# A change to a kernel

A Trainium2 kernel in raw Bass. Each change is traced through the code before it is run; then its result is given, and at the end why.

## The inputs

From the reference program:

~~~python
D_MODEL = 1024
BATCH = 1
SEQ = 512
DEPTH = 1
D_MIX = 2 * D_MODEL
SSD_INNER = D_MIX // 2
SSD_HEAD_DIM = 64
SSD_HEADS = SSD_INNER // SSD_HEAD_DIM
SSD_GROUPS = 2
SSD_HEADS_PER_GROUP = SSD_HEADS // SSD_GROUPS
SSD_STATE = 128
CONV_WIDTH = 4
CONV_DIM = SSD_INNER + 2 * SSD_GROUPS * SSD_STATE
CHUNK = 128
POOL_WINDOWS = (2, 4, 8, 16)
POOL_WIDTH = D_MIX - SSD_INNER
POOL_GROUP_DIM = POOL_WIDTH // len(POOL_WINDOWS)
IN_PROJ_DIM = SSD_INNER + CONV_DIM + SSD_HEADS + POOL_WIDTH
MEM_LEN = 256
XATTN_HEADS = 4
XATTN_HEAD_DIM = D_MODEL // XATTN_HEADS
D_FF = int(math.ceil((8 * D_MODEL / 3) / 256) * 256)
EPS = 1e-6
DEPTH_2 = 2
CHUNK_2 = 64
Q_BLOCK = 128
N_MIXERS = 2
HEAD_DIM = 128
N_MEM = 256
MEM_HEADS = 4
MEM_WIDTH = MEM_HEADS * HEAD_DIM
MIX_WIDTH = 2 * D_MODEL
CONV_WIDTH_2 = MIX_WIDTH - MEM_WIDTH
CONV_KERNEL = 31
ATT_HEADS = (MIX_WIDTH - MEM_WIDTH) // HEAD_DIM
ATT_WIDTH = ATT_HEADS * HEAD_DIM
IDX_HEADS = 8
IDX_DIM = 64
TOPK_MAX = 256
NEG = -1e30
def setup_inputs(seed=0):
    out = dict(first_inputs(seed))
    for name, value in second_inputs(seed + 1).items():
        if name != "x":
            out[name + "_2"] = value
    return out
def setup_inputs(seed=0):
    import zlib
    import numpy as np
    out = dict(_drawn_inputs(seed))
    spreads = {}
    factors = {'conv_b': 2.897,
     'd_skip': 5.67,
     'ssd_norm': 4.102,
     'pool_scale': 4.26,
     'xattn_norm': 8.0,
     'mem_norm': 8.0,
     'ffn_norm': 3.824,
     'mem_2': 3.003,
     'mem_ln_g_2': 8.0,
     'mem_ln_b_2': 8.0,
     'a_conv_b_2': 8.0,
     'a_ln_g_2': 5.576,
     'a_ln_b_2': 8.0,
     'a_w_mkv_2': 3.614,
     'a_post_b_2': 4.059,
     'b_w_mkv_2': 4.921,
     'b_post_b_2': 5.681}
    for name, (base, spread) in spreads.items():
        noise = np.random.default_rng([zlib.crc32(name.encode()), seed]).standard_normal(out[name].shape)
        drawn = base * np.exp(spread * noise) if base else spread * noise
        out[name] = __import__('jax').numpy.asarray(drawn.astype(out[name].dtype))
    for name, factor in factors.items():
        out[name] = (out[name] * factor).astype(out[name].dtype)
    return out
~~~

## The kernel

This version passes the check below. Parts that the changes do not touch are left out, as marked.

~~~python
from contextlib import ExitStack
import numpy as np
import concourse.bass as bass
from concourse import mybir
ALU = mybir.AluOpType
ACT = mybir.ActivationFunctionType
AX = mybir.AxisListType
F32 = mybir.dt.float32
F32R = mybir.dt.float32r
P = 128
D = 1024
DT = D // P
T = 512
# ... lines 14 to 16 left out
KT = 8
# ... lines 18 to 49 left out
    at, n = {}, 0
    for name, size in sizes:
        at[name] = n
# ... lines 53 to 76 left out
UNITS = [x for s in SLOT_UNITS for x in s]
# ... lines 78 to 86 left out
TASKS, N_TASKS = plan(
# ... lines 88 to 91 left out
    + [("mem2", 4), ("stat2", 1)]
    + [("s1_0", 2), ("s1_1", 2)] + [t for m in range(TT) for t in [(f"pT1_{m}", 2)] + ([(f"s1_{m + 2}", 2)] if m < TT - 2 else [])]
# ... lines 94 to 100 stand in the diff
        more = min((4 if j % 2 == 0 else 3) if j >= 4 else 0, len(CONV_POOL) * TAPS - n)
        plan_.append(range(n, n + more))
        n += more
    assert n == len(CONV_POOL) * TAPS
    return plan_
TAPS_AFTER = taps_after()
# ... lines 107 to 112 stand in the diff
    for i in range(N_TASKS):
        if i == TASKS["stat4"] + 1:
# ... lines 115 to 119 left out
        if i == CONV_FROM:
            CONV_BEFORE.extend(uses[2:])
# ... lines 122 to 130 stand in the diff
                    uses[q] += 1
        BANK.append(b)
# ... lines 133 to 135 left out
PARAM_SETS = [
# ... lines 137 to 139 left out
    [("mem_ln_g", "mem_ln_g_2", 8), ("mem_ln_b", "mem_ln_b_2", 8), ("a_conv_b", "a_conv_b_2", 12),
     ("a_ln_g", "a_ln_g_2", 12), ("a_ln_b", "a_ln_b_2", 12), ("a_post_g", "a_post_g_2", 8),
     ("a_post_b", "a_post_b_2", 8), ("b_post_g", "b_post_g_2", 8), ("b_post_b", "b_post_b_2", 8)],
] + [[(f"a_conv_w{i}", "a_conv_w_2", 124)] for i in range(3)]
SET_ROWS = [sum(r for _, _, r in s) for s in PARAM_SETS]
COL = {}
# ... lines 146 to 148 left out
        COL[_n] = _c
        _c += _r
N_COLS = _c
def program(nc, A, out):
    with ExitStack() as ctx:
        def sem(name):
            return ctx.enter_context(nc.semaphore(name))
        top = [nc.sbuf_base + 31 & ~31]
        ctx.enter_context(nc.sbuf_tensor("sbuf_map", [P, (nc.sbuf_usable_end - top[0]) // 4 - 16], F32))
        end = nc.sbuf_usable_end
        def at(name, shape, offset, dt=F32):
            return nc.alloc_sbuf_tensor_at(name, shape, dt, offset=offset)
# ... lines 161 to 165 left out
        KB = 1024
        hT = at("hT", [P, DT, T], region(16 * KB))
# ... lines 168 to 171 left out
        x_hi = at("x_hi", [P, DT, T], rX, F32R)
        x_lo = at("x_lo", [P, DT, T], region(16 * KB), F32R)
        rY = region(48 * KB)
# ... lines 175 to 179 left out
        rK = region(16 * KB)
# ... lines 181 to 187 left out
        ones = at("ones", [P, P], region(512))
        tri = at("tri", [P, P], region(512))
        cols = at("cols", [P, N_COLS], region(4 * N_COLS))
        eps = at("eps", [P, 2], region(8))
        bc = at("bc", [P, 3, HEADS], region(192))
        rSm = region(1856)
        rN = rS + 32 * KB
        rstd = at("rstd", [P, T], rN)
        mean = at("mean", [P, T], rN + 2 * KB)
# ... lines 197 to 284 left out
        isc = at("isc", [P, 9 * P], rY + 43 * KB)
        wi = at("wi", [P, TT, IH], rY + 43 * KB + 36 * P)
        m8 = at("m8", [P, 8], rY + 43 * KB + 36 * P + 128)
        dist = at("dist", [P, T], rN)
        rring = at("rring", [P, 2, T], rN + 2 * KB)
        pB2 = [at(f"pB2_{i}", [P, T], o) for i, o in enumerate((rN + 2 * KB, rN + 4 * KB, rN + 6 * KB, rY + 34 * KB))]
        pB = at("pB", [P, 4, T], rK)
        pTB = at("pTB", [P, TT, 4 * P], rY + 24 * KB)
        y0_hi = at("y0_hi", [P, 4, T], rY, F32R)
        y0_lo = at("y0_lo", [P, 4, T], rM, F32R)
        ym_hi = at("ym_hi", [P, MH_, T], rM + 8 * KB, F32R)
        ym_lo = at("ym_lo", [P, MH_, T], rK + 8 * KB, F32R)
# ... lines 297 to 302 stand in the diff
        def p_unit(u, i):
# ... lines 304 to 311 left out
        def a_parts(k):
            if k >= AH:
                return ya_hi[:, k - 8, :], ya_lo[:, k - AH, :]
            return (ya0_hi[:, k, :], ya_lo[:, 4 + k, :]) if k < 4 else (x_hi[:, k - 4, :], x_lo[:, k - 4, :])
# ... lines 316 to 322 left out
        t_bank = ctx.enter_context(nc.psum_tensor("t_bank", [P, 4, T], F32))
# ... lines 324 to 333 left out
        t_ready = sem("t_ready")
        t_free = [sem(f"t_free{i}") for i in range(4)]
        const_ready = sem("const_ready")
        dve_chain, act_chain, pool_chain = sem("dve_chain"), sem("act_chain"), sem("pool_chain")
        cols_ready = sem("cols_ready")
        mem1_sq, mem1_n, m1_hi, m1_lo = sem("mem1_sq"), sem("mem1_n"), sem("m1_hi"), sem("m1_lo")
        h_tile = sem("h_tile")
# ... lines 341 to 361 stand in the diff
        q_ready, mx_ready, e_ready, p_ready, pT_ready = sem("q_ready"), sem("mx_ready"), sem("e_ready"), sem("p_ready"), sem("pT_ready")
        o_hi, o_lo = sem("o_hi"), sem("o_lo")
        mem2_n, m2_hi, m2_lo, mvar = sem("mem2_n"), sem("m2_hi"), sem("m2_lo"), sem("mvar")
# ... lines 365 to 372 stand in the diff
        qm_ready, gate_ready = sem("qm_ready"), sem("gate_ready")
# ... lines 374 to 376 left out
        cn_ready, cs_ready, yf_ready, yf_hi, yf_lo = sem("cn_ready"), sem("cs_ready"), sem("yf_ready"), sem("yf_hi"), sem("yf_lo")
# ... lines 378 to 384 stand in the diff
        col = {n: (lambda c: (lambda k: cols[:, c + k:c + k + 1]))(c) for n, c in COL.items()}
        def w_cols(name, c0, k0=0):
            w = A[name][0]
            return lambda c: w[k0 * P:(k0 + KT) * P, bass.ds(c0 + c, WC)].rearrange("(k p) c -> p k c", p=P)
        def load_params(queue, s0, s1, done):
            for s in range(s0, s1):
                r = 0
                for name, arr, n in PARAM_SETS[s]:
                    if len(A[arr].shape) == 1:
                        v = A[arr].rearrange("(r c) -> r c", c=P)
                    elif len(A[arr].shape) == 2:
                        v = A[arr].rearrange("a (r c) -> (a r) c", c=P)
# ... lines 397 to 400 left out
                    queue.dma_start(p_rows[r:r + n, s, :], v).then_inc(done, 16)
# ... lines 402 to 404 left out
        def _(sp):
            def slot_free(j):
                sp.wait_ge(w_split, j - 1)
            def load(j, par, src, kt=KT, c=(0, WC)):
                h = kt // 2
                for a, b in ((0, h), (h, kt)):
                    sp.dma_start(w_raw[:, par, a:b, c[0]:c[1]], src[:, a:b, :]).then_inc(w_loaded[par], 16)
# ... lines 412 to 425 left out
            for m in range(TT):
                sp.dma_start(x_nat[:, m, :], A["x"][0][m * P:(m + 1) * P, :]).then_inc(in_x[m], 16)
# ... lines 428 to 435 left out
            sp.dma_start(mem1[:], A["mem"][0].rearrange("(m p) d -> p m d", p=P)).then_inc(in_mem1, 16)
            load_params(sp, 1, 5, in_small[1])
            for i, n in enumerate(("dt_bias", "a_log", "d_skip")):
                sp.dma_start(bc[:, i, :], A[n][0].partition_broadcast(P)).then_inc(in_bc, 16)
# ... lines 440 to 445 left out
            def broadcast_decays(c):
                src = acs_rows[c].rearrange("(k i) q -> k i q", i=2).partition_broadcast(P)
                dst = decays(c)
                for h in range(2):
                    sp.dma_start(dst[:, 4 * h:4 * h + 4], src[:, 4 * h:4 * h + 4]).then_inc(in_abc[c], 16)
            stream(JOBS["z"], 1, w_cols("w_in", Z0))
            sp.wait_ge(acs_moved, 1)
            sp.dma_start(acs_rows.rearrange("c h q -> h c q"), acsT[0:HEADS, :].rearrange("h (c q) -> h c q", c=CHUNKS)).then_inc(acs_out, 16)
            stream(JOBS["z"] + 1, 1, w_cols("w_in", Z0 + WC))
            sp.wait_ge(acs_out, 16)
# ... lines 456 to 461 left out
            sp.wait_ge(w_used, JOBS["z"] + 4)
            broadcast_decays(1)
            stream(JOBS["wo_pool"] + 1, 1, w_cols("w_out_mix", WC, 8))
            sp.wait_ge(t_ready, TASKS["ydiag0"] + 2)
            broadcast_decays(2)
            stream(JOBS["wo_pool"] + 2, 1, w_cols("w_out_mix", 2 * WC, 8))
            sp.wait_ge(y_ready, 2)
# ... lines 469 to 471 left out
            sp.wait_ge(y_ready, CHUNKS)
            sp.dma_start(mem2[:], A["mem_2"][0].rearrange("(m p) d -> p m d", p=P)).then_inc(in_mem2, 16)
# ... lines 474 to 478 left out
            sp.wait_ge(kv_ready, 1)
            sp.wait_ge(t_ready, TASKS[f"s1_{TT - 1}"] + 2)
            sp.dma_start(k_m[0][:], k_t[:]).then_inc(kv_moved, 16)
            sp.dma_start(v_m[0][:], v_t[:]).then_inc(kv_moved, 16)
            f0 = 0
            for c, n in enumerate(FF_CHUNKS):
                gu = A["w_gate_up"][0].rearrange("(k p) c -> p k c", p=P)
                base = JOBS[f"gu{c}"]
                with sp.Fori(0, n // 2) as t:
                    for i in range(2):
                        par = (base + i) % 2
                        slot_free(t * 2 + (base + i))
                        for h in range(2):
                            src = gu[:, :, bass.ds(t * (2 * P) + (h * D_FF + (f0 + i) * P), P)]
                            sp.dma_start(w_raw[:, par, :, h * P:(h + 1) * P], src).then_inc(w_loaded[par], 16)
# ... lines 494 to 504 left out
            with sp.Fori(0, GLU_1 // 2) as t:
                for i in range(2):
                    par = (base + i) % 2
                    slot_free(t * 2 + (base + i))
                    for h in range(2):
                        sp.dma_start(w_raw[:, par, :, h * P:(h + 1) * P], aw[:, :, bass.ds(t * (2 * P) + (h * CW + i * P), P)]).then_inc(w_loaded[par], 16)
            stream(JOBS["a_qm"], 2, w_cols("a_w_in_2", 2 * CW))
            for i in range(GLU_1, CT_):
                j = JOBS["a_glu2"] + i - GLU_1
                slot_free(j)
                for h in range(2):
                    c = h * CW + i * P
                    sp.dma_start(w_raw[:, j % 2, :, h * P:(h + 1) * P], aw[:, :, c:c + P]).then_inc(w_loaded[j % 2], 16)
# ... lines 518 to 520 left out
            def out_halves(base, w):
                for i in range(4):
                    j = base + i
                    slot_free(j)
                    for h, r0 in enumerate((AH, 0)):
                        src = w[r0 * P:(r0 + 4) * P, i * WC:(i + 1) * WC].rearrange("(k p) c -> p k c", p=P)
                        sp.dma_start(w_raw[:, j % 2, 4 * h:4 * h + 4, :], src).then_inc(w_loaded[j % 2], 16)
# ... lines 528 to 530 left out
            bw = A["b_w_in_2"][0].rearrange("(k p) c -> p k c", p=P)
            j = JOBS["b_k"]
            slot_free(j)
            for n, (c0, src, w) in enumerate(((0, int(o[1]), P), (P, int(o[4]), ID), (P + ID, int(o[4]), ID))):
                sp.dma_start(w_raw[:, j % 2, :, c0:c0 + w], bw[:, :, src:src + w]).then_inc(w_loaded[j % 2], 16)
            j = JOBS["b_v"]
            slot_free(j)
            for n, (c0, src, w) in enumerate(((0, int(o[2]), P), (P, int(o[5]), IH))):
                sp.dma_start(w_raw[:, j % 2, :, c0:c0 + w], bw[:, :, src:src + w]).then_inc(w_loaded[j % 2], 16)
            stream(JOBS["b_qi"], 2, w_cols("b_w_in_2", int(o[3])))
            stream(JOBS["b_qm"], 2, w_cols("b_w_in_2", int(o[6])))
            stream(JOBS["b_q"], 6, w_cols("b_w_in_2", 0))
            stream(JOBS["b_gate"], 2, w_cols("b_w_in_2", int(o[7]) + AH * P))
# ... lines 544 to 552 stand in the diff
        @block.gpsimd
        def _(pool):
            pool_n = [0]
            def link(ins):
                pool_n[0] += 1
                ins.then_inc(pool_chain, 1)
                pool.wait_ge(pool_chain, pool_n[0])
# ... lines 560 to 562 left out
            link(nc.gpsimd.memset(ones[:], 1.0))
            link(nc.gpsimd.affine_select(out=tri[:], in_=ones[:], compare_op=ALU.is_ge, fill=0.0, base=0,
# ... lines 565 to 571 left out
            nc.gpsimd.memset(eps[:, 1:2], LN_EPS).then_inc(const_ready, 1)
            def split(par):
                nc.gpsimd.tensor_scalar(w_hi[:, par], w_raw[:, par], 1.0, 0.0, ALU.mult, ALU.add).then_inc(pool_chain, 1)
# ... lines 575 to 585 left out
            def front_hi(dst, src):
                pool_n[0] += 1
                nc.gpsimd.tensor_scalar(dst, src, 1.0, 0.0, ALU.mult, ALU.add).then_inc(pool_chain, 1)
                pool.wait_ge(pool_chain, pool_n[0])
            for j, (kind, i) in enumerate(FRONT):
# ... lines 591 to 597 left out
                if j in KV_BY_ACT:
                    pool.wait_ge(kv_rounded, KV_BY_ACT.index(j) + 1)
# ... lines 600 to 623 left out
            def tap(n):
# ... lines 625 to 629 left out
                if k in (1, 3):
                    if k == 1 and n > TAPS:
                        pool.wait_ge(pconv_done, n // TAPS)
                    nc.gpsimd.tensor_tensor(acc_k[:], prod[(n - 1) % 4][:], p[:], ALU.add).then_inc(tap_chain, 2)
                    return
                pool.wait_ge(tap_chain, n - 1)
                nc.gpsimd.tensor_tensor(acc_k[:], acc_k[:], p[:], ALU.add).then_inc(tap_chain, 1)
                if k == TAPS - 1:
                    pool.wait_ge(tap_chain, n + 1)
                    nc.gpsimd.tensor_tensor(hc[:, tile, HP:HP + T], pacc[0][:], pacc[1][:], ALU.add).then_inc(pconv_done, 1)
# ... lines 640 to 650 left out
                    job(t * 2 + i, i, t * 32 + 32, t * 2 + (i - 1))
            pool.wait_ge(mm_o, TT)
# ... lines 653 to 659 stand in the diff
            job(odd + 1, 1, 32 * (odd // 2) + 32, odd)
            with pool.Fori(odd // 2 + 1, N_JOBS // 2) as t:
# ... lines 662 to 667 stand in the diff
                pe.wait_ge(w_split, j + 1)
                if free is not None:
                    pe.wait_ge(g_free[par], free)
            def products_T(par, hi, lo, kt=KT, n=T, k0=0, x0=0, pair=None, w=None, between=None):
                pair = par if pair is None else pair
                wh, wl = (w_hi[:, par], w_lo[:, par]) if w is None else w
                for f in range(2):
                    for k in range(kt):
                        ws = slice(f * P, (f + 1) * P)
                        for q, (ww, xx) in enumerate(((wh, hi), (wh, lo), (wl, hi))):
                            xk = xx(x0 + k) if callable(xx) else xx[:, x0 + k, 0:n]
                            last = nc.tensor.matmul(g_bank[:, 2 * pair + f, 0:n], ww[:, k0 + k, ws], xk,
                                                    start=(k == 0 and q == 0), stop=(k == kt - 1 and q == 2))
                        if between is not None:
                            between(f * kt + k)
                return last
# ... lines 684 to 703 left out
            def jobs(base, n, work):
                def one(j, par, free):
                    slot(j, par, free)
                    work(par).then_inc(w_used, 1)
                if base < 2 or n < 4:
                    for i in range(n):
                        j = base + i
                        one(j, j % 2, j // 2 if j >= 2 else None)
                    return
                with pe.Fori(0, n // 2) as t:
                    for i in range(2):
                        one(t * 2 + (base + i), (base + i) % 2, t + (base + i) // 2)
                for i in range(n // 2 * 2, n):
                    one(base + i, (base + i) % 2, (base + i) // 2)
            def bank(i):
                if BEFORE[i]:
                    pe.wait_ge(t_free[BANK[i]], BEFORE[i])
                return t_bank[:, BANK[i], :]
# ... lines 722 to 731 left out
            def squares_sum(i, nth):
                b = bank(i)
                pe.wait_ge(sq_used, nth * (DT - 1))
                nc.tensor.matmul(b, ones[:], sq_sum[:], start=True, stop=True).then_inc(t_ready, 1)
# ... lines 736 to 738 left out
            nc.tensor.transpose(bank(TASKS["params0"])[:, 0:n], p_rows[0:n, 0, :], ident[0:n, 0:n]).then_inc(t_ready, 1)
# ... lines 740 to 745 left out
            def params_1():
                pe.wait_ge(in_small[1], 16 * sum(len(s) for s in PARAM_SETS[1:]))
# ... lines 748 to 753 left out
                nc.tensor.transpose(bank(TASKS["params1"] + 1)[:, 0:n], p_rows[0:n, 4, :], ident[0:n, 0:n]).then_inc(t_ready, 1)
# ... lines 755 to 785 left out
            for j, (kind, i) in enumerate(FRONT):
# ... lines 787 to 791 left out
                if i == 0 and kind == "xbc":
                    for k in range(KT):
# ... lines 794 to 797 left out
                        pe.wait_ge(nlo_ready, k + 1)
# ... lines 799 to 808 left out
                if kind == "kv1k":
                    products_T(j % 2, m_hi, m_lo, n=MEM, w=wts).then_inc(w_used, 1)
                elif kind == "kv1v":
                    products_nat(j % 2, m_hi, m_lo, MT, w=wts).then_inc(w_used, 1)
                else:
                    if i == 1:
                        products_T(j % 2, x_hi, x_lo, w=wts, between=turns).then_inc(w_used, 1)
                    else:
                        products_T(j % 2, x_hi, x_lo, w=wts).then_inc(w_used, 1)
# ... lines 818 to 865 left out
            for c in range(CHUNKS):
# ... lines 867 to 872 left out
                if c:
                    pe.wait_ge(prev_ready, c)
# ... lines 875 to 894 left out
            products_as_ready(JOBS["wo_ssd"], x_hi, x_lo, lambda k: pe.wait_ge(ys_lo, 8 * (CHUNKS - 1) + k + 1))
# ... lines 896 to 904 left out
            products_as_ready(JOBS["q1"], y_hi, y_lo, lambda k: pe.wait_ge(nlo_ready, DT + k + 1))
# ... lines 906 to 908 left out
            pe.wait_ge(v1_ready, 4)
# ... lines 910 to 944 left out
            products_as_ready(JOBS["gu0"], x_hi, x_lo, lambda k: pe.wait_ge(nlo_ready, 2 * DT + k + 1))
# ... lines 946 to 957 left out
            products_as_ready(JOBS["a_glu"], x_hi, x_lo, lambda k: pe.wait_ge(nlo_ready, 3 * DT + k + 1))
# ... lines 959 to 1000 left out
            for n, k in enumerate(CONV_POOL + CONV_DVE):
                if n >= len(CONV_POOL):
                    pe.wait_ge(conv_done, n - len(CONV_POOL) + 1)
# ... lines 1004 to 1007 left out
            def out_first(base, parts, lo0):
# ... lines 1009 to 1011 left out
                for k in range(KT):
                    pe.wait_ge(yf_lo, lo0 + k + 1)
                    for f in range(2):
                        ws = slice(f * P, (f + 1) * P)
                        for q, (ww, xx) in enumerate(((w_hi, hi), (w_hi, lo), (w_lo, hi))):
# ... lines 1017 to 1019 left out
                jobs(base + 1, 3, lambda par: products_T(par, hi, lo))
            out_first(JOBS["a_out"], a_parts, 0)
            products_as_ready(JOBS["a_out"] + 4, x_hi, x_lo, lambda k: pe.wait_ge(yf_lo, 8 + k + 1))
            def last_output_jobs(base, name, layer):
                ln, h0 = TASKS[f"ln_{name}"], 48 + 16 * layer + 8
                jobs(base + 5, 1, lambda par: products_T(par, x_hi, x_lo))
                b = bank(ln)
                pe.wait_ge(h_done, h0 + 2)
# ... lines 1028 to 1044 stand in the diff
                last.then_inc(t_ready, 1)
                b = bank(ln + 3)
                pe.wait_ge(ln_var, layer + 1)
# ... lines 1048 to 1053 stand in the diff
                    last = nc.tensor.matmul(b[:, m * P:(m + 1) * P], ltok[:, 2, m:m + 1].to_broadcast([P, P]), ident[:], start=True, stop=True)
                last.then_inc(t_ready, 1)
            last_output_jobs(JOBS["a_out"], "a", 0)
            products_as_ready(JOBS["b_k"], x_hi, x_lo, lambda k: pe.wait_ge(nlo_ready, 4 * DT + k + 1))
            jobs(JOBS["b_v"], 1, lambda par: products_nat(par, x_hi, x_lo, TT, n=P + IH))
            def indexer(g):
                for i in range(4 * g, 4 * g + 4):
# ... lines 1061 to 1063 left out
                    b = bank(TASKS[f"idx{g}"] + i % 4)
# ... lines 1065 to 1074 left out
            def logits(u):
                qb, hg = UNITS[u]
                per = 4 // logit_banks(u)
                pe.wait_ge(b_in, 3 + 2 * (hg + 1))
# ... lines 1079 to 1086 left out
            def values(u):
                qb = UNITS[u][0]
                b = bank(TASKS[f"bV{u}"])
                pe.wait_ge(uT_ready, sum(UNITS[x][0] + 1 for x in range(u + 1)))
# ... lines 1091 to 1118 left out
            products_as_ready(JOBS["b_out"] + 4, x_hi, x_lo, lambda k: pe.wait_ge(yf_lo, 24 + k + 1))
# ... lines 1120 to 1126 stand in the diff
                last.then_inc(t_ready, 1)
        @block.scalar
        def _(act):
            def copy(o, i, scale=1.0):
                return nc.scalar.activation(o, i, ACT.Copy, scale=scale)
            def ready(i):
                act.wait_ge(t_ready, i + 1)
                return t_bank[:, BANK[i], :]
# ... lines 1135 to 1137 left out
            def link(ins):
                act_n[0] += 1
                ins.then_inc(act_chain, 1)
                act.wait_ge(act_chain, act_n[0])
# ... lines 1142 to 1154 left out
            nc.scalar.activation(mstat[:, 12:16], mstat[:, 8:12], ACT.Sqrt, bias=eps[:, 0:1], scale=1.0 / D).then_inc(x_std, 1)
# ... lines 1156 to 1162 left out
            for k in range(DT):
                b = ready(TASKS["xn"] + k)
                copy(x_hi[:, k, :], b, col["mix_norm"](k)).then_inc(nhi_ready, 1)
# ... lines 1166 to 1169 left out
            nc.scalar.activation(mstat[:, 2:4], mstat[:, 0:2], ACT.Sqrt, bias=eps[:, 0:1], scale=1.0 / D).then_inc(mem1_sq, 1)
            def params_and_memory():
# ... lines 1172 to 1182 left out
                for i in range(4):
                    b = ready(TASKS["mem1"] + i)
                    for kk in range(2):
                        k = 2 * i + kk
                        copy(m_hi[:, k, :], b[:, kk * MEM:(kk + 1) * MEM], col["mem_norm"](k)).then_inc(m1_hi, 1)
                for k in range(DT):
                    i = TASKS["x"] + k
                    b = ready(i)
                    copy(hT[:, k, :], b).then_inc(h_tile, 1)
                    act.wait_ge(h_tile, k + 1)
                    act.nop().then_inc(t_free[BANK[i]], 1)
            def kv_round(j):
                if j in KV_BY_ACT:
                    act.wait_ge(w_loaded[j % 2], 32 * (j // 2 + 1))
                    nc.scalar.activation(kv_hi[KV_AT.index(j) % 2][:], w_raw[:, j % 2], ACT.Copy).then_inc(kv_rounded, 1)
# ... lines 1198 to 1201 left out
            def v1_evac(i):
# ... lines 1203 to 1206 left out
                act.nop().then_inc(v1_ready, 1)
# ... lines 1208 to 1275 left out
            act.wait_ge(ac_ready, 1)
            nc.scalar.activation(eacs[:], acs[:], ACT.Exp)
            nc.scalar.activation(dtd[:], dtd[:], ACT.Exp)
            nc.scalar.activation(cdec[:], cdec[:], ACT.Exp).then_inc(ac_exp, 1)
# ... lines 1280 to 1363 left out
            def exps1(m):
# ... lines 1365 to 1367 left out
                for q in range(2):
                    i = TASKS[f"s1_{m}"] + q
                    b = ready(i)
                    for s in range(2):
                        h = 2 * q + s
                        last = nc.scalar.activation(pr[:, m % 2, h, :], b[:, s * MEM:(s + 1) * MEM], ACT.Exp,
                                                    bias=sst[:, m, 1, h:h + 1], scale=1.0 / 16, accum_out=sst[:, m, 2, h:h + 1])
# ... lines 1375 to 1411 left out
            for k in range(DT):
# ... lines 1413 to 1415 left out
                copy(x_hi[:, k, :], b).then_inc(nhi_ready, 1)
# ... lines 1417 to 1440 left out
            def glu_sigmoid(j, i):
                act.wait_ge(w_used, j + 1)
                nc.scalar.activation(nring[:, i % 2, :], g_bank[:, 2 * (j % 2) + 1, :], ACT.Sigmoid).then_inc(glu_s, 1)
# ... lines 1444 to 1474 left out
            def mem_late(layer, n):
                if n < 8 and n % 2 == 0:
# ... lines 1477 to 1480 left out
                    for q in range(2):
                        i = TASKS[f"ms{layer}_{m}"] + q
                        b = ready(i)
                        for s in range(2):
                            h = 2 * q + s
                            last = nc.scalar.activation(prm[:, h, :], b[:, s * MEM:(s + 1) * MEM], ACT.Exp,
                                                        bias=mst[:, 4 * layer + m, 1, h:h + 1], scale=float(P) ** -0.5,
# ... lines 1488 to 1525 left out
            for k in range(CT_):
# ... lines 1527 to 1529 left out
                nc.scalar.activation(sqa[k % len(sqa)], hc[:, k, HP:HP + T], ACT.Square).then_inc(csq_ready, 1)
# ... lines 1531 to 1540 left out
            for k in range(CT_):
# ... lines 1542 to 1544 left out
                nc.scalar.activation(hc[:, k, HP:HP + T], hc[:, k, HP:HP + T], ACT.Silu, bias=col["a_ln_b"](k),
                                     scale=col["a_ln_g"](k)).then_inc(cs_ready, 1)
# ... lines 1547 to 1550 left out
            def layer_norm(name, layer, last_norm):
                ln = TASKS[f"ln_{name}"]
                for k in range(DT):
# ... lines 1554 to 1573 stand in the diff
            copy(kB[:], g_bank[:, 2 * (j % 2), :])
            link(copy(kiT[:], g_bank[:, 2 * (j % 2) + 1, :]))
# ... lines 1576 to 1610 left out
            def values(u):
                qb, hg = UNITS[u]
# ... lines 1613 to 1661 left out
                    mem_late(1, n + 1)
            act.wait_ge(w_used, JOBS["b_gate"] + 8)
# ... lines 1664 to 1673 stand in the diff
        def _(dve):
            v = nc.vector
            chain = [0]
            def link(ins, behind=0):
                ins.then_inc(dve_chain, 1)
                chain[0] = chain[0] + 1
                dve.wait_ge(dve_chain, chain[0] - behind)
            def done(ins, *signals):
                link(ins)
                for s in signals:
                    dve.nop().then_inc(s, 1)
            def ready(i):
                dve.wait_ge(t_ready, i + 1)
                return t_bank[:, BANK[i], :]
# ... lines 1688 to 1723 left out
            for k in range(DT):
                r = TASKS["xn"] + k
                b = ready(r)
                dve.wait_ge(nhi_ready, k + 1)
# ... lines 1728 to 1811 left out
            dve.wait_ge(ac_exp, 1)
# ... lines 1813 to 1820 left out
            def chunk_inputs(c):
# ... lines 1822 to 1827 left out
                ins.then_inc(xdt_ready, 1)
# ... lines 1829 to 2009 left out
            def final_lo(k):
                dve.wait_ge(nhi_ready, 3 * DT + k + 1)
# ... lines 2012 to 2016 left out
            for k in range(DT):
                dve.wait_ge(t_free[N4_BANK[k]], N4_BEFORE[k])
                v.scalar_tensor_tensor(t_bank[:, N4_BANK[k], :], hT[:, k, :], col["final_norm"](k), r4, ALU.mult, ALU.mult).then_inc(nt_ready, 1)
# ... lines 2020 to 2024 left out
            def gated(tile, i):
                par = (JOBS["a_glu"] + i) % 2
                dve.wait_ge(glu_s, tile + 1)
# ... lines 2028 to 2058 left out
            def mem_max(layer, m):
# ... lines 2060 to 2063 left out
                v.tensor_scalar(mst[:, 4 * layer + m, 1, :], mst[:, 4 * layer + m, 0, :], -float(P) ** -0.5, None, ALU.mult).then_inc(mm_max, 1)
# ... lines 2065 to 2091 left out
            for k in range(CT_):
                c = hc[:, k, HP:HP + T]
                v.tensor_tensor(c, c, mean[:], ALU.subtract).then_inc(cent_ready, 1)
# ... lines 2095 to 2129 left out
            for k in range(CT_ + 2):
                if k < CT_:
                    c = hc[:, k, HP:HP + T]
                    v.tensor_tensor(c, c, rstd[:], ALU.mult).then_inc(cn_ready, 1)
# ... lines 2134 to 2143 left out
            def layer_norm(name, layer, gain, bias, last_norm):
                ln, base = TASKS[f"ln_{name}"], JOBS[f"{name}_out"]
                sums = [t_bank[:, q, :] for q, _ in LN_SUMS[f"ln_{name}"]]
                def centre(k0, k1):
                    for k in range(k0, k1):
                        v.scalar_tensor_tensor(hT[:, k, :], ready(ln), -1.0 / (2 * P), hT[:, k, :], ALU.mult, ALU.add).then_inc(ln_cent, 1)
                def add_up(k0, k1):
                    for k in range(k0, k1):
                        dve.wait_ge(ln_cent, DT * layer + k + 1)
                        dve.wait_ge(ln_sq, DT * layer + k + 1)
                        for q, new, first in ((0, hT[:, k, :], hT[:, 0, :]), (1, nring[:, k % 2, :], nring[:, 0, :])):
                            ins = v.tensor_tensor(ln_s[:, q, :] if k == 5 else sums[q], first if k == 1 else sums[q], new, ALU.add)
                            if k == 5:
                                done(ins, ln_sums, t_free[LN_SUMS[f"ln_{name}"][q][0]])
# ... lines 2158 to 2163 stand in the diff
                add_up(1, 4)
                add_out(base, 6, 7)
# ... lines 2166 to 2168 left out
                centre(6, 8)
# ... lines 2170 to 2178 stand in the diff
                        done(v.reciprocal(ltok[:, 2, :], ltok[:, 1, :]), ln_rtok)
                    link(v.scalar_tensor_tensor(hT[:, k, :], d, -1.0 / D, hT[:, k, :], ALU.mult, ALU.add))
                dve.wait_ge(ln_d, layer + 1)
                dve.nop().then_inc(t_free[BANK[ln + 1]], 1)
                def lo_part(k):
                    dve.wait_ge(nhi_ready, 4 * DT + k + 1)
                    v.scalar_tensor_tensor(x_lo[:, k, :], hT[:, k, :], bias(k), x_hi[:, k, :].bitcast(F32),
                                           ALU.add, ALU.subtract).then_inc(nlo_ready, 1)
                for k in range(DT):
# ... lines 2188 to 2203 stand in the diff
            link(v.tensor_scalar(dist[:], dist_i[:], 0.0, None, ALU.add))
# ... lines 2205 to 2208 left out
            def accumulate(g):
                for i in range(4 * g, 4 * g + 4):
# ... lines 2211 to 2214 left out
                    if h == 0:
                        ins = v.tensor_scalar(sc, r, wi[:, qb, h:h + 1], 0.0, ALU.mult, ALU.add)
# ... lines 2217 to 2232 left out
            def unit(u):
                qb, hg = UNITS[u]
# ... lines 2235 to 2298 left out
            for k in range(4, AH):
# ... lines 2300 to 2308 stand in the diff
          "a_ln_b_2", "a_w_mkv_2", "a_w_out_2", "a_post_g_2", "a_post_b_2", "b_w_in_2", "b_w_mkv_2", "b_w_out_2",
          "b_post_g_2", "b_post_b_2"]
def kernel(**inputs):
# ... lines 2312 to 2318 left out
    out = nc.dram_tensor("out", (1, T, D), F32, kind="ExternalOutput").ap()
# ... lines 2320 to 2322 left out
~~~

## The check

Each version is built for the chip and then run in the instruction-level simulator with its race detector on. The run must end, and the outputs must be finite and agree with the reference within bounds. A version can fail by a data race, a semaphore race, a deadlock, NaN or inf, wrong values, a read of memory that it has not written, or a refusal by the build. The simulator fills memory that was never written with NaN and refuses most reads of bytes that still belong to an earlier tile.

## Change 1, to the kernel above

~~~diff
--- before.py
+++ after.py
@@ -94,7 +94,7 @@
     + [("pv1", 8), ("stat3", 1), ("stat4", 1)]
     + [t for n in range(9) for t in mem_early_tasks(0, n) + mem_late_tasks(0, n)] + [("a_mean", 1), ("a_var", 1), ("ln_a", 5)]
     + [(f"idx{g}", 4) for g in range(5)] + mem_late_tasks(1, 0) + [t for n in range(N_SLOTS) for t in slot_tasks(n)]
-    + [("ln_b", 5), ("out", 8)])
+    + [("ln_b", 4), ("out", 8)])
 def taps_after():
     n, plan_ = 0, []
     for j in range(JOBS["a_out"] - JOBS["a_glu"]):
@@ -107,6 +107,8 @@
 CONV_FROM, CONV_TO = TASKS["ms0_0"], TASKS["a_mean"]
 BANK, BEFORE, CONV_BEFORE = [], [], []
 LN_SUMS = {}
+OUT_BY_ACT = [0, 2, 4]
+GAIN_DVE = 5
 N4_BANK, N4_BEFORE = [], []
 def plan_banks():
     uses = [0] * 4
@@ -122,9 +124,9 @@
             uses[2] += 1
             uses[3] += 1
         b = i % 2 if CONV_FROM <= i < CONV_TO + 2 else i % 4
-        for name in ("ln_a", "ln_b"):
-            if TASKS[name] <= i < TASKS[name] + 5:
-                b = (TASKS[name] + (0, 3, 0, 1, 2)[i - TASKS[name]]) % 4
+        for name, n in (("ln_a", 5), ("ln_b", 4)):
+            if TASKS[name] <= i < TASKS[name] + n:
+                b = (TASKS[name] + (0, 3, 1, 2, 0)[i - TASKS[name]]) % 4
             if i == TASKS[name]:
                 LN_SUMS[name] = [((b + 1 + q) % 4, uses[(b + 1 + q) % 4]) for q in range(2)]
                 for q, _ in LN_SUMS[name]:
@@ -297,6 +299,9 @@
         onat = at("onat", [P, 8, T], rS + 8 * KB)
         ln_s = at("ln_s", [P, 2, T], rS)
         ltok = at("ltok", [P, 3, TT], rSm + 1152)
+        gneg = at("gneg", [P, DT], rSm + 1216)
+        hg = at("hg", [P, GAIN_DVE, T], rY + 24 * KB)
+        b_row = at("b_row", [P, D], rK)
         dist_i = at("dist_i", [P, T], rK, mybir.dt.int32)
         ast = at("ast", [P, 13, 3, 4], rSm)
         mst = at("mst", [P, 8, 4, MH_], rSm + 640)
@@ -341,21 +346,20 @@
         sq_ready, sq_used = sem("sq_ready"), sem("sq_used")
         std_ready = sem("std_ready")
         nt_ready, nhi_ready, nlo_ready = sem("nt_ready"), sem("nhi_ready"), sem("nlo_ready")
-        k1_ready, v1_ready = sem("k1_ready"), sem("v1_ready")
+        v1_ready = sem("v1_ready")
         raw_ready = sem("raw_ready")
         conv_ready, silu_ready = sem("conv_ready"), sem("silu_ready")
         xs_ready = sem("xs_ready")
         dt_moved = sem("dt_moved")
         dtx, sp_e, sp_l, adt_ready = sem("dtx"), sem("sp_e"), sem("sp_l"), sem("adt_ready")
-        ac_ready, ac_exp, small_ready = sem("ac_ready"), sem("ac_exp"), sem("small_ready")
+        ac_ready, ac_exp = sem("ac_ready"), sem("ac_exp")
         d_hi, d_lo, d_ready, pool_group = sem("d_hi"), sem("d_lo"), sem("d_ready"), sem("pool_group")
         mvar_root, m2_t = sem("mvar_root"), sem("m2_t")
         yp_hi, yp_lo = sem("yp_hi"), sem("yp_lo")
         zs_ready = sem("zs_ready")
         acs_moved, acs_out, in_abc, relu_d = sem("acs_moved"), sem("acs_out"), [sem(f"in_abc{c}") for c in range(CHUNKS)], sem("relu_d")
         seg_ready, m_ready = sem("seg_ready"), sem("m_ready")
-        cb_ready = sem("cb_ready")
-        xdt_ready, prev_ready, prev_used = sem("xdt_ready"), sem("prev_ready"), sem("prev_used")
+        xdt_ready, prev_ready = sem("xdt_ready"), sem("prev_ready")
         y_ready, ysq_ready, yr_ready, yn_ready = sem("y_ready"), sem("ysq_ready"), sem("yr_ready"), sem("yn_ready")
         ys_hi, ys_lo = sem("ys_hi"), sem("ys_lo")
         h_done = sem("h_done")
@@ -365,8 +369,7 @@
         sg_ready, ga_ready, ff_hi, ff_lo = sem("sg_ready"), sem("ga_ready"), sem("ff_hi"), sem("ff_lo")
         kv_ready, kv_moved, gs_ready = sem("kv_ready"), sem("kv_moved"), sem("gs_ready")
         out_done = [sem("out_done0"), sem("out_done1")]
-        kb_used = sem("kb_used")
-        glu_s, conv_done, pads_a = sem("glu_s"), sem("conv_done"), sem("pads_a")
+        glu_s, conv_done = sem("glu_s"), sem("conv_done")
         glu_done, a_hi, tap_chain, pconv_done = sem("glu_done"), sem("a_hi"), sem("tap_chain"), sem("pconv_done")
         a_prod = sem("a_prod")
         out_hi = sem("out_hi")
@@ -378,7 +381,8 @@
         b_in, dist_ready, qi_ready = sem("b_in"), sem("dist_ready"), sem("qi_ready")
         relu_ready, acc_done = sem("relu_ready"), sem("acc_done")
         um_ready, ue_ready, up_ready, uT_ready, uo_ready = sem("um_ready"), sem("ue_ready"), sem("up_ready"), sem("uT_ready"), sem("uo_ready")
-        on_act, on_dve, fin_ready = sem("on_act"), sem("on_dve"), sem("fin_ready")
+        on_act, on_pool, on_dve, in_brow = sem("on_act"), sem("on_pool"), sem("on_dve"), sem("in_brow")
+        fin_dve, fin_act, hg_ready = sem("fin_dve"), sem("fin_act"), sem("hg_ready")
         ln_cent, ln_sq, ln_sq_used, ln_sums = sem("ln_cent"), sem("ln_sq"), sem("ln_sq_used"), sem("ln_sums")
         ln_dd = sem("ln_dd")
         ln_d, ln_pool, ln_var, ln_std, ln_rtok = sem("ln_d"), sem("ln_pool"), sem("ln_var"), sem("ln_std"), sem("ln_rtok")
@@ -544,9 +548,14 @@
             stream(JOBS["b_gate"] + 2, 6, w_cols("b_w_in_2", int(o[7])))
             out_halves(JOBS["b_out"], A["b_w_out_2"][0])
             stream(JOBS["b_out"] + 4, 4, w_cols("b_w_out_2", 0, 4))
+            sp.wait_ge(t_ready, TASKS["ln_b"])
+            sp.dma_start(b_row[:], A["b_post_b_2"][0].partition_broadcast(P)).then_inc(in_brow, 16)
             for i in range(8):
                 h, m = i // 4, i % 4
-                sp.wait_ge((on_act, on_dve)[i % 2], i // 2 + 1)
+                if i in OUT_BY_ACT:
+                    sp.wait_ge(on_pool, OUT_BY_ACT.index(i) + 1)
+                else:
+                    sp.wait_ge(on_dve, sum(q not in OUT_BY_ACT for q in range(i + 1)))
                 sp.dma_start(out[0, m * P:(m + 1) * P, h * T:(h + 1) * T], onat[:, i, :]).then_inc(out_done[i % 2], 16)
             for done_sem in out_done:
                 sp.wait_ge(done_sem, 16 * 4)
@@ -653,7 +662,7 @@
             nc.gpsimd.iota(dist_i[:], pattern=[[-1, T]], base=T - P, channel_multiplier=1).then_inc(dist_ready, 1)
             def less_rest_of_mean(layer):
                 pool.wait_ge(ln_d, layer + 1)
-                for k in range(4, DT):
+                for k in range((4, GAIN_DVE)[layer], DT):
                     nc.gpsimd.tensor_tensor(hT[:, k, :], hT[:, k, :], mean[:], ALU.subtract).then_inc(ln_pool, 1)
             job(odd, 0, 32 * (odd // 2) + 48, odd - 1)
             less_rest_of_mean(0)
@@ -662,6 +671,11 @@
                 for i in range(2):
                     job(t * 2 + i, i, t * 32 + (32 + 16 * (i == 0)), t * 2 + (i - 1))
             less_rest_of_mean(1)
+            pool.wait_ge(in_brow, 16)
+            for n, i in enumerate(OUT_BY_ACT):
+                h = i // 4
+                pool.wait_ge(on_act, n + 1)
+                nc.gpsimd.tensor_tensor(onat[:, i, :], onat[:, i, :], b_row[:, h * T:(h + 1) * T], ALU.add).then_inc(on_pool, 1)
         @block.tensor
         def _(pe):
             def slot(j, par, free):
@@ -1028,17 +1042,20 @@
                 for k in range(2):
                     last = nc.tensor.matmul(b, ones[:], hT[:, k, :], start=(k == 0), stop=(k == 1))
                 last.then_inc(t_ready, 1)
-                jobs(base + 6, 2, lambda par: products_T(par, x_hi, x_lo))
-                b = bank(ln + 1)
-                pe.wait_ge(ln_sums, 2 * layer + 1)
-                nc.tensor.matmul(b, ones[:], ln_s[:, 0, :], start=True, stop=False)
+                jobs(base + 6, 1, lambda par: products_T(par, x_hi, x_lo))
+                def first_sums(step):
+                    if step == 12:
+                        for q in range(2):
+                            b = bank(ln + 1 + q)
+                            pe.wait_ge(ln_sums, 2 * layer + 1 + q)
+                            nc.tensor.matmul(b, ones[:], ln_s[:, q, :], start=True, stop=False)
+                jobs(base + 7, 1, lambda par: products_T(par, x_hi, x_lo, between=first_sums))
+                b = t_bank[:, BANK[ln + 1], :]
                 for k in (6, 7):
                     pe.wait_ge(ln_cent, DT * layer + k + 1)
                     last = nc.tensor.matmul(b, ones[:], hT[:, k, :], start=False, stop=(k == 7))
                 last.then_inc(t_ready, 1)
-                b = bank(ln + 2)
-                pe.wait_ge(ln_sums, 2 * layer + 2)
-                nc.tensor.matmul(b, ones[:], ln_s[:, 1, :], start=True, stop=False)
+                b = t_bank[:, BANK[ln + 2], :]
                 for k in (6, 7):
                     pe.wait_ge(ln_sq, DT * layer + k + 1)
                     last = nc.tensor.matmul(b, ones[:], nring[:, k % 2, :], start=False, stop=(k == 7))
@@ -1048,6 +1065,8 @@
                 for m in range(TT):
                     last = nc.tensor.transpose(b[:, m * P:(m + 1) * P], rstd[:, m * P:(m + 1) * P], ident[:])
                 last.then_inc(t_ready, 1)
+                if layer == 1:
+                    return
                 b = bank(ln + 4)
                 pe.wait_ge(ln_rtok, layer + 1)
                 for m in range(TT):
@@ -1120,7 +1139,9 @@
             last_output_jobs(JOBS["b_out"], "b", 1)
             for i in range(8):
                 h, m = i // 4, i % 4
-                pe.wait_ge(fin_ready, 4 * h + 4)
+                pe.wait_ge(fin_dve, (4, GAIN_DVE)[h])
+                if h:
+                    pe.wait_ge(fin_act, DT - GAIN_DVE)
                 b = bank(TASKS["out"] + i)
                 for q in range(4):
                     last = nc.tensor.transpose(b[:, q * P:(q + 1) * P], hT[:, 4 * h + q, m * P:(m + 1) * P], ident[:])
@@ -1554,20 +1575,25 @@
                     act.wait_ge(ln_cent, DT * layer + k + 1)
                     if k >= 2:
                         act.wait_ge(ln_sq_used, 6 * layer + k - 1)
+                    if k == 6:
+                        link(nc.scalar.activation(ltok[:, 0, 0:1], eps[:, 1:2], ACT.Sqrt))
                     nc.scalar.activation(nring[:, k % 2, :], hT[:, k, :], ACT.Square).then_inc(ln_sq, 1)
+                    if last_norm and k < GAIN_DVE:
+                        copy(hg[:, k, :], hT[:, k, :], col["b_post_g"](k)).then_inc(hg_ready, 1)
                 copy(mean[:], ready(ln + 1), 1.0 / D).then_inc(ln_d, 1)
                 nc.scalar.activation(rstd[:], ready(ln + 1), ACT.Square).then_inc(ln_dd, 1)
-                link(nc.scalar.activation(ltok[:, 0, 0:1], eps[:, 1:2], ACT.Sqrt))
                 b = ready(ln + 3).rearrange("p (m q) -> p m q", m=TT)[:, :, 0]
                 link(nc.scalar.activation(ltok[:, 1, :], b, ACT.Sqrt, bias=eps[:, 1:2], scale=1.0 / (D * D)))
                 act.nop().then_inc(t_free[BANK[ln + 3]], 1)
                 act.nop().then_inc(ln_std, 1)
+                if last_norm:
+                    for k in range(GAIN_DVE, DT):
+                        act.wait_ge(ln_pool, 4 + k - GAIN_DVE + 1)
+                        copy(hT[:, k, :], hT[:, k, :], col["b_post_g"](k)).then_inc(fin_act, 1)
+                    return
                 for k in range(DT):
                     act.wait_ge(nt_ready, (1 + layer) * DT + k + 1)
-                    if last_norm:
-                        nc.scalar.activation(hT[:, k, :], hT[:, k, :], ACT.Identity, bias=col["b_post_b"](k)).then_inc(fin_ready, 1)
-                    else:
-                        nc.scalar.activation(x_hi[:, k, :], hT[:, k, :], ACT.Identity, bias=col["a_post_b"](k)).then_inc(nhi_ready, 1)
+                    nc.scalar.activation(x_hi[:, k, :], hT[:, k, :], ACT.Identity, bias=col["a_post_b"](k)).then_inc(nhi_ready, 1)
             layer_norm("a", 0, False)
             j = JOBS["b_k"]
             act.wait_ge(w_used, j + 1)
@@ -1664,10 +1690,11 @@
             for k in range(4, AH):
                 y_hi_part(4 + k, k)
             layer_norm("b", 1, True)
-            for i in range(0, 8, 2):
+            act.wait_ge(ln_rtok, 2)
+            for i in OUT_BY_ACT:
                 r = TASKS["out"] + i
                 b = ready(r)
-                link(copy(onat[:, i, :], b))
+                link(copy(onat[:, i, :], b, ltok[:, 2, i % 4:i % 4 + 1]))
                 act.nop().then_inc(t_free[BANK[r]], 1)
                 act.nop().then_inc(on_act, 1)
         @block.vector
@@ -2158,6 +2185,8 @@
                             else:
                                 link(ins)
                         dve.nop().then_inc(ln_sq_used, 2 if k == 1 else 1)
+                if last_norm:
+                    link(v.tensor_scalar(gneg[:], cols[:, COL["b_post_g"]:COL["b_post_g"] + DT], -1.0 / D, None, ALU.mult))
                 for q, before in LN_SUMS[f"ln_{name}"]:
                     dve.wait_ge(t_free[q], before)
                 centre(0, 4)
@@ -2170,9 +2199,24 @@
                 dve.wait_ge(ln_cent, DT * (layer + 1))
                 dve.nop().then_inc(t_free[BANK[ln]], 1)
                 d = ready(ln + 1)
+                def less_d(k, d):
+                    dve.wait_ge(hg_ready, k + 1)
+                    done(v.scalar_tensor_tensor(hT[:, k, :], d, gneg[:, k:k + 1], hg[:, k, :], ALU.mult, ALU.add), fin_dve)
+                if last_norm:
+                    less_d(0, d)
                 dve.wait_ge(ln_dd, layer + 1)
                 done(v.scalar_tensor_tensor(rstd[:], ready(ln + 2), float(D), rstd[:], ALU.mult, ALU.subtract),
                      t_free[BANK[ln + 2]], ln_var)
+                if last_norm:
+                    for k in range(GAIN_DVE):
+                        if k == 3:
+                            dve.wait_ge(ln_std, layer + 1)
+                            done(v.reciprocal(ltok[:, 2, :], ltok[:, 1, :]), ln_rtok)
+                        if k >= 1:
+                            less_d(k, d)
+                    dve.wait_ge(ln_d, layer + 1)
+                    dve.nop().then_inc(t_free[BANK[ln + 1]], 1)
+                    return
                 for k in range(4):
                     if k == 2:
                         dve.wait_ge(ln_std, layer + 1)
@@ -2188,16 +2232,15 @@
                     if k >= 4:
                         dve.wait_ge(ln_pool, 4 * layer + k - 3)
                     v.scalar_tensor_tensor(hT[:, k, :], hT[:, k, :], gain(k), ready(ln + 4), ALU.mult, ALU.mult).then_inc(nt_ready, 1)
-                    if k and not last_norm:
+                    if k:
                         lo_part(k - 1)
                 dve.wait_ge(nt_ready, (1 + layer) * DT + DT)
                 dve.nop().then_inc(t_free[BANK[ln + 4]], 1)
-                if not last_norm:
-                    lo_part(DT - 1)
-                    dve.wait_ge(nlo_ready, 5 * DT)
-                    for k in range(DT):
-                        ins = v.tensor_scalar(hT[:, k, :], hT[:, k, :], bias(k), None, ALU.add)
-                    link(ins)
+                lo_part(DT - 1)
+                dve.wait_ge(nlo_ready, 5 * DT)
+                for k in range(DT):
+                    ins = v.tensor_scalar(hT[:, k, :], hT[:, k, :], bias(k), None, ALU.add)
+                link(ins)
             add_out(JOBS["a_out"], 1, 6)
             layer_norm("a", 0, col["a_post_g"], col["a_post_b"], False)
             dve.wait_ge(dist_ready, 1)
@@ -2300,9 +2343,12 @@
                 y_rest(4 + k, k)
             add_out(JOBS["b_out"], 0, 6)
             layer_norm("b", 1, col["b_post_g"], col["b_post_b"], True)
-            for i in range(1, 8, 2):
-                r = TASKS["out"] + i
-                done(v.tensor_copy(onat[:, i, :], ready(r)), t_free[BANK[r]], on_dve)
+            dve.wait_ge(in_brow, 16)
+            for i in range(8):
+                if i not in OUT_BY_ACT:
+                    r = TASKS["out"] + i
+                    done(v.scalar_tensor_tensor(onat[:, i, :], ready(r), ltok[:, 2, i % 4:i % 4 + 1],
+                                                b_row[:, i // 4 * T:(i // 4 + 1) * T], ALU.mult, ALU.add), t_free[BANK[r]], on_dve)
 _NAMES = ["x", "mem", "mix_norm", "w_in", "conv_w", "conv_b", "dt_bias", "a_log", "d_skip", "ssd_norm", "pool_w",
           "pool_scale", "w_out_mix", "xattn_norm", "mem_norm", "w_q", "w_kv", "w_o", "ffn_norm", "w_gate_up", "w_down",
           "final_norm", "mem_2", "mem_ln_g_2", "mem_ln_b_2", "a_w_in_2", "a_conv_w_2", "a_conv_b_2", "a_ln_g_2",
~~~

### Trace

1. The hunks, in order.
   - Task list: `("ln_b", 5)` becomes 4.
   - `OUT_BY_ACT`, `GAIN_DVE` are added.
   - `plan_banks`: LN bank offsets go from (0,3,0,1,2) to (0,3,1,2,0).
   - New buffers: `gneg` (rSm+1216), `hg` (rY+24 KB), `b_row` (rK).
   - Semaphores: seven are dropped; `on_pool`, `in_brow`, `fin_dve`, `fin_act`, `hg_ready` are new.
   - SP: loads `b_row` and has new output waits.
   - Pool: subtraction starts at 5 in layer 1, then bias adds on `onat`.
   - PE: first sums are issued inside job base+7, there is an early return for layer 1, and new `fin_*` waits.
   - ACT: Sqrt moves to k == 6; it adds `hg` copies, gain on tiles 5..7, and scaled output copies.
   - DVE: `gneg`, `less_d`, an early return, and scaled output with bias.

2. Banks. Let L = TASKS[name] % 4. The sums take L+1 and L+2, ln takes L, ln+1 takes L+3, ln+2 takes L+1, ln+3 takes L+2, ln+4 takes L. `uses` for both sums banks rises at i == ln, so `BEFORE[ln+2]` and `BEFORE[ln+3]` include the release that `add_up` posts at k == 5. In layer 1, out0..out3 fall on L, L+1, L+2, L+3, last held by ln, ln+2, ln+3, ln+1. Each is released: DVE for ln, ln+2 and ln+1, ACT's nop for ln+3. The counts agree.

3. Can PE block for ever inside job base+7? `first_sums` fires at step 12 of 0..15 (f = 1, k = 4). It waits for `ln_sums` 2*layer+1, then 2*layer+2, from `add_up` at k = 5. That needs tiles 4 and 5, from job base+6, whose `w_used` is already issued. Lines 2166 to 2168 are left out; whether `add_up` of 5 precedes the add of job 7 cannot be read there. The printed dependencies do not require job 7 for tile 5. `bank(ln+1)` waits for an earlier tenant of L+3.

4. Do the interleaved groups damage each other? `start=True` goes to L+3 and L+1, while the job writes `g_bank`. The Trainium skill's PSUM page says `first_mm` clears bits only in the output's own bank. Later matmuls for k = 6, 7 continue with start=False, and nothing else starts in those banks. `t_ready` is raised for ln+1 before ln+2, matching the task order.

5. `nring` with the moved Sqrt: k = 6 waits for `ln_sq_used` 6*layer+5, reached after k = 4 was added (2, 3, 4, 5). The slot is free. The Sqrt writes `ltok[:, 0, 0:1]`, which no printed line reads.

6. Space. `ltok` ends at rSm+1200; `gneg` covers 1216..1248 of 1856. `hg` is 5*2048 = 10 KB, rY+24..34 KB; `pB2[3]` begins exactly at rY+34 KB. It covers `pTB`, whose readers are attention matmuls before the `b_out` jobs, and ACT waits for `ln_cent`, which follows them. Names in the left-out lines cannot be checked.

7. `b_row` covers rK..rK+4 KB, over `pB` and `dist_i`; `ym_lo` starts at rK+8 KB. SP waits for `t_ready` ≥ TASKS["ln_b"], so every attention task has finished. Readers wait for `in_brow` 16, a full DMA count.

8. Arithmetic. For k < 5, `hg` = g·x and `less_d` gives d·(−g/D) + g·x = g·(x − mean). For k = 5, 6, 7 Pool subtracts `mean` and ACT multiplies by g. Layer 0 gives `ln_pool` 4 and ACT waits for 5, 6, 7, which matches. The output is scaled by `ltok[:, 2, i % 4]`, a per-partition token scale after the transpose, plus `b_row` of half h. That is the required LayerNorm.

9. Output counts. `fin_dve` reaches 5 and PE asks 4, then 5; `fin_act` reaches 3 and PE asks 3. `on_act` 1, 2, 3 feeds Pool, and `on_pool` 1, 2, 3 feeds SP for i = 0, 2, 4. DVE handles 1, 3, 5, 6, 7 and SP asks for 1, 2, 3, 4, 5. `out_done` gets four increments each. ACT waits for `ln_rtok` 2, once per layer. No hang here.

10. Operand legality. Pool's adds touch SBUF only. `less_d` has one PSUM tensor, one SBUF tensor and an SBUF pointer scalar. The output form is the same.

11. `hT` overwritten by `less_d`: DVE waits for `hg_ready` k+1, raised after ACT's Square and copy of tile k on a FIFO engine. PE's reads of tiles 0 and 1 finished before ln+1. This write is ordered.

12. Who else reads bank L+3 while `less_d(0, d)` runs? After ln+1's `t_ready`, ACT runs `copy(mean[:], ready(ln + 1), 1.0 / D)` and `nc.scalar.activation(rstd[:], ready(ln + 1), ACT.Square)`. Before the change, DVE's first use of `d` came after `dve.wait_ge(ln_dd, layer + 1)`, so both ACT reads were over. Now layer 1 runs `d = ready(ln + 1)`, `less_d(0, d)`, and only then `ln_dd`.

13. Does another wait order them? `less_d(0)` waits for `hg_ready` 1, raised at ACT's k = 0, long before its `mean` copy. `dve.wait_ge(ln_d, layer + 1)` stands after all the `less_d` calls, and guards only the release. Both engines wake on the same `t_ready` value and stream 512 columns of the same bank on all 128 partitions. The PSUM page counts a ScalarE read beside a VectorE read of one bank and quadrant as a collision, giving an error and wrong read data. Tiles 1..4 come after `ln_dd` and are clean.

14. Remaining places. The removed semaphores have no printed user. `hg` in `logits`, `values` and `unit` is local to those functions. In layer 0, DVE still waits for `ln_dd` before subtracting `d`.

15. Weighing. The bank plan, counts, aliases and arithmetic close on the printed lines. The one open access is step 13: unordered same-bank reads by ACT and DVE in the last LayerNorm, present on any schedule where both follow `t_ready`. Both accesses are reads, so a detector that ignores read pairs would let the version pass with right values. By the hardware rule it is a PSUM bank conflict, and that is the forecast, with considerable doubt.

Verdict before the run: it fails with a data race (chance of passing: 47 in 100).

### Result

The version failed with a data race.

~~~text
PsumBankConflict: PSUM bank conflict (core 0): DVE READ(t_bank) and the earlier Activation READ(t_bank) both use PSUM bank 5, partitions 0-31, and nothing orders them: the earlier instruction is Activation instruction #792 and engine DVE is only synchronized with Activation instructions through #787.
Prior Instruction I-11214 : ACT Activation wait:S[t_ready]>=248 out=[dt.float32@rstd_73_set:[[512, 128], [1, 512]]] in=[dt.float32@t_bank_set+512:[[2048, 128], [1, 512]], 0, 1, 0] func=ActivationFunctionType.Square  update:S[ln_dd]++1
Current Instruction I-14656 : DVE TensorScalarPtr wait:S[hg_ready]>=1 out=[dt.float32@hT_49_set:[[4096, 128], [1, 512]]] in=[dt.float32@t_bank_set+512:[[2048, 128], [1, 512]], dt.float32@gneg_171_set:[[8, 128], [1, 1]], dt.float32@hg_172_set:[[2560, 128], [1, 512]]] op0=AluOpType.mult reverse0=False op1=AluOpType.add reverse1=False apply_transpose=False is_tensor_scalar_addr=False is_scalar_tensor_tensor=True is_tensor_tensor_scan=False negate_second_output=False  update:S[dve_chain]++1
~~~

## Trying a fix

Steps 12 and 13 found this: Activation #792 is the Square read updating `ln_dd`, while the DVE read with `gneg` and `hg` is `less_d(0, d)`, synchronized only through #787. The repair can put the existing `ln_dd` wait before that call, which can keep its place before the variance instruction.

~~~diff
--- before.py
+++ after.py
@@ -2203,7 +2203,7 @@
                     dve.wait_ge(hg_ready, k + 1)
                     done(v.scalar_tensor_tensor(hT[:, k, :], d, gneg[:, k:k + 1], hg[:, k, :], ALU.mult, ALU.add), fin_dve)
+                dve.wait_ge(ln_dd, layer + 1)
                 if last_norm:
                     less_d(0, d)
-                dve.wait_ge(ln_dd, layer + 1)
                 done(v.scalar_tensor_tensor(rstd[:], ready(ln + 2), float(D), rstd[:], ALU.mult, ALU.subtract),
                      t_free[BANK[ln + 2]], ln_var)
~~~

`ln_dd` is raised by the Square, which follows the `mean` copy on ACT, so both ACT reads end before `less_d(0, d)`. No count changes, and ACT reaches the Square without anything from that DVE call, so no cycle appears. Layer 0 keeps its order. The remaining risk is a fault hidden behind this one, in the aliases of `hg` and `b_row` or in the output banks; the printed waits cover these, so passing is likely. Chance of passing: 86 in 100.

The patched version passed the check.

The run confirms, in the simulator and not on a chip, that the `ln_dd` wait removes the conflict, and no second fault shows. The patch cures it: `less_d(0, d)` keeps its place before the variance instruction and gives up only the overlap with ACT's two reads. The forecast's "the printed waits cover these" is too wide, since left-out lines may also use the space of `hg` and `b_row`. No other printed read of `d` needs mending.

## Why change 1 failed

The deciding rule is in the Trainium skill's PSUM page, and the check enforces it: ScalarE and VectorE accesses to one bank and quadrant collide, read against read included. Overlapping in time on a chip, they raise the error and mostly return wrong data. No chip run is shown. Before the change these lines were protected because every DVE use of `d` stood after `dve.wait_ge(ln_dd, layer + 1)`.

The trace in hindsight. The forecast before the run of the change was right, and steps 12 and 13 decided it. The message settles the doubt in step 15 whether the detector counts a pair of reads: it does. Step 3 left the order of `add_up` at k = 5 to left-out lines, and step 6 left other buffers over `hg` to them; the patched version keeps both unchanged.

To carry over. When a read of a PSUM tile is moved ahead of a semaphore wait, list every other engine's access to that bank in the same 32-partition quadrants, reads included, and check that some remaining wait orders each of them.
